# A change to a kernel

A Trainium2 kernel in raw Bass. Each change is traced through the code before it is run; then its result is given, and at the end why.

## The inputs

From the reference program:

~~~python
D_MODEL = 1024
BATCH = 1
SEQ = 256
DEPTH = 1
GRID_W = 64
CTX_LEN = 256
N_HEADS = 4
D_KEY = D_MODEL // 2
D_VAL = D_MODEL
HEAD_K = D_KEY // N_HEADS
HEAD_V = D_VAL // N_HEADS
DECAY_RANK = 16
DECAY_TAU = 16.0
CHUNK = 64
D_CONV = D_MODEL
CONV_W = 3
D_FF = ((-(-8 * D_MODEL // 3)) + 255) // 256 * 256
EPS = 1e-6
IN_SPLITS = (D_KEY, D_KEY, D_VAL, D_VAL, 2 * DECAY_RANK, D_CONV, D_CONV, D_CONV, D_MODEL, D_MODEL)
N_IN = sum(IN_SPLITS)
Q_BLOCK = 128
D_FF_2 = 2816
FFN_RES_WEIGHT = 0.5
ADA_SUBLAYERS = 3
ADA_WIDTH = ADA_SUBLAYERS * 3 * D_MODEL
MLA_HEADS = 8
MLA_Q_RANK = 256
MLA_KV_RANK = 128
MLA_NOPE = 64
MLA_ROPE = 32
MLA_V = 64
ROPE_THETA = 10000.0
CA_HEADS = 8
CA_HEAD_DIM = 64
CA_LEFT_CHUNKS = 8
CA_BAND = CA_LEFT_CHUNKS + 1
MAX_REL_DIST = 256
CA_WIDTH = CA_HEADS * CA_HEAD_DIM
MLA_OUT_WIDTH = MLA_HEADS * MLA_V
W_IN_COLS = MLA_Q_RANK + MLA_KV_RANK + MLA_ROPE + 3 * CA_WIDTH + 2 * D_MODEL
NEG_INF = -1e30
_drawn_inputs = setup_inputs
def setup_inputs(seed=0):
    out = dict(first_inputs(seed))
    for name, value in second_inputs(seed + 1).items():
        if name != "x":
            out[name + "_2"] = value
    return out
def setup_inputs(seed=0):
    import zlib
    import numpy as np
    out = dict(_drawn_inputs(seed))
    spreads = {}
    factors = {'ctx': 2.909,
     'c_ctx': 4.092,
     'b_ada': 4.261,
     'g_mix': 6.292,
     'w_dec_up': 3.168,
     'b_dec': 38.377,
     'g_head': 64.0,
     'g_ffn': 29.118,
     'g_final': 2.794,
     'mla_q_norm_2': 8.0,
     'mla_kv_norm_2': 3.252,
     'rel_bias_2': 4.617,
     'ffn2_norm_2': 3.999}
    for name, (base, spread) in spreads.items():
        noise = np.random.default_rng([zlib.crc32(name.encode()), seed]).standard_normal(out[name].shape)
        drawn = base * np.exp(spread * noise) if base else spread * noise
        out[name] = __import__('jax').numpy.asarray(drawn.astype(out[name].dtype))
    for name, factor in factors.items():
        out[name] = (out[name] * factor).astype(out[name].dtype)
    return out
~~~

## The kernel

This version passes the check below. Parts that the changes do not touch are left out, as marked.

~~~python
import math
from contextlib import ExitStack
import concourse.bass as bass
from concourse import mybir
F32 = mybir.dt.float32
F32R = mybir.dt.float32r
U32 = mybir.dt.uint32
I32 = mybir.dt.int32
ALU = mybir.AluOpType
ACT = mybir.ActivationFunctionType
AX = mybir.AxisListType
P = 128
D = 1024
T = 256
# ... lines 15 to 34 left out
P1 = ([("dd", 0)] + [("k", n) for n in range(2)] + [("v", n) for n in range(4)] + [("q", n) for n in range(2)]
      + [(s, n) for n in range(4) for s in ("cb", "cc", "ch")] + [("g", n) for n in range(4)]
      + [("conv_out", n) for n in range(4)] + [(s, n) for s in ("ga", "gb") for n in range(4)]
# ... lines 38 to 46 left out
U_K, U_V, U_Q, U_CB = (P1.index((s, 0)) for s in ("k", "v", "q", "cb"))
TOKEN_MAJOR = ("v", "g", "mix_out", "ql", "kl", "cv", "out2")
def unit_banks(base, plan):
    banks, held, before = [], {}, []
    for n, (kind, m) in enumerate(plan):
        if n == 0:
            b = [0, 7] if kind == "dd" else [0]
        elif kind in DUAL:
            b = [4, 7] if n % 2 == 0 else [5, 6]
        elif kind in ("uq", "ukv"):
            b = [0, 1, 2, 3]
        elif kind in ("bra", "brb"):
            b = [4, 5] if m % 2 == 0 else [6, 7]
        else:
            b = [4 + n % 2]
        before.append(sorted({held[x] for x in b if x in held}))
        for x in b:
            held[x] = n
        banks.append(b)
    return banks, before
BANKS1, BEFORE1 = unit_banks(0, P1)
BANKS2, BEFORE2 = unit_banks(0, P2)
DVE_EVACS = ("ch", "g", "gla_out", "mix_out", "bra", "brb", "out2")
def evac_counts(plan, start_act, start_dve):
    a, v, out = start_act, start_dve, []
    for kind, _ in plan:
        if kind in DVE_EVACS:
            v += 1
            out.append(("dve", v))
        else:
            a += 1
            out.append(("act", a))
    return out, a, v
EV1, A1, V1 = evac_counts(P1, 0, 0)
EV2, _, _ = evac_counts(P2, A1, V1)
JOBS = []
for _kind in ("mla", "ca"):
    JOBS += [(_kind, 0, (0, 2, 4, 6)), (_kind, 0, (1, 3, 5, 7))]
    JOBS += [(_kind, 1, hs) for hs in ((0, 2), (1, 3), (4, 6), (5, 7))]
NJ = len(JOBS)
ADA = []
for _blk, _col in ((0, 2), (0, 3), (0, 4), (0, 5),
                   (1, 0), (1, 1), (1, 2), (1, 3), (1, 4),
                   (1, 5), (1, 6), (1, 7),
                   (1, 8)):
    ADA += [(_blk, _col * D + 256 * n) for n in range(4)]
NADA1, NADAF, NADA2 = 16, 10, 12
ADA_P2 = NADA1 + 2 * NADAF
ADA_LAST = ADA_P2 + NADA2
ADA_FFN = [n for n in range(len(ADA)) if NADA1 <= n < ADA_P2 or n >= ADA_LAST]
ADA_MIX = [n for n in range(len(ADA)) if n not in ADA_FFN]
ADA_DVE = [n for n in range(len(ADA)) if n in ADA_FFN or ADA_P2 <= n < ADA_P2 + 4]
ADA_POOL = [n for n in range(len(ADA)) if n not in ADA_DVE]
LAST_STEPS = (0, NF - 4, NF - 3, NF - 2)
def ada_pos(n):
    return n if n < NADA1 else n - NADA1 if n < ADA_P2 else n - ADA_P2
GATE_UNITS = [0, 12, 24, 36, 48]
NORM_UNITS = {2: (4, 8), 3: (16, 20), 4: (28, 32), 5: (40, 44)}
VEC = {"g_mix": 0, "g_ffn": 8, "ffn1_norm_2": 16, "mix_norm_2": 24, "ffn2_norm_2": 32,
# ... lines 106 to 111 stand in the diff
    with ExitStack() as ctx:
        def sb(name, shape, dt=F32):
            return ctx.enter_context(nc.sbuf_tensor(name, shape, dt))
        def sem(name):
            return ctx.enter_context(nc.semaphore(name))
        X = sb("X", [P, TT, D])
        raw = [sb(f"raw{i}", [P, KD * UC]) for i in range(RING)]
        whi = [sb(f"whi{i}", [P, KD * UC], F32R) for i in range(RING)]
        wlo = [sb(f"wlo{i}", [P, KD * UC], F32R) for i in range(RING)]
        ada_raw = sb("ada_raw", [P, KD, UC])
        A_both = sb("A_both", [P, KD, 2, T], F32R)
        A_hi, A_lo = A_both[:, :, 0, :], A_both[:, :, 1, :]
        B_hi = sb("B_hi", [P, KD, T], F32R)
        B_lo = sb("B_lo", [P, KD, T], F32R)
        KB = 256
        arena = sb("arena", [P, 87 * KB])
        ones = sb("ones", [P, P])
        twin = [ctx.enter_context(nc.psum_tensor(f"twin{i}", [P, 2, 512], F32)) for i in range(4)]
        bank = [twin[i // 2][:, i % 2, :] for i in range(8)]
        def at(kb, words):
            return arena[:, int(kb * KB):int(kb * KB) + words]
        def at3(kb, *shape):
            n = math.prod(shape)
            v = at(kb, n)
            if len(shape) == 2:
                return v.rearrange("p (a b) -> p a b", a=shape[0])
            if len(shape) == 3:
                return v.rearrange("p (a b c) -> p a b c", a=shape[0], b=shape[1])
            return v
        ident = at(85, P)
        small = int(85.5 * KB)
        used = [0]
        def cols(*shape):
            n = math.prod(shape)
            v = arena[:, small + used[0]:small + used[0] + n]
            used[0] += n
            assert used[0] <= 384
            return v if len(shape) == 1 else v.rearrange("p (a b) -> p a b", a=shape[0])
        vec = cols(80)
        bcol = cols(BROWS)
        c3 = cols(KD, 3)
        shift = cols(2, KD)
        scale = cols(2, KD)
        ss = cols(16)
        rstd = cols(16)
        part8 = cols(8)
        oss = cols(8)
        orstd = cols(8)
        one = cols(1)
        mhalf = cols(4)
        trig = cols(2 * TT * HR)
# ... lines 163 to 247 left out
        dve_evac = sem("dve_evac")
# ... lines 249 to 271 left out
        as_mm = sem("as_mm")
# ... lines 273 to 361 left out
        x_part = sem("x_part")
# ... lines 363 to 375 left out
        def ada_done(n):
            if n in ADA_DVE:
                return ada_mac, KD * (ada_order(n) + 1)
            return ada_sum, ada_order(n) + 1
# ... lines 380 to 396 left out
        def unit_source(kind, n):
            w1, w2 = a["w_in"][0], a["w_in_2"][0]
            first = {"dd": (w1, DD0), "k": (w1, K0), "v": (w1, V0), "q": (w1, Q0), "g": (w1, G0), "cb": (w1, CB0),
                     "cc": (w1, CC0), "ch": (w1, CHH0), "ga": (w1, GA0), "gb": (w1, GB0),
                     "conv_out": (a["w_conv_out"][0], 0), "gla_out": (a["w_gla_out"][0], 0),
# ... lines 402 to 422 left out
        def _(sp):
# ... lines 424 to 429 left out
            def load_ada(n):
                sp.wait_ge(*ada_done(n - 1))
                sp.dma_start(ada_raw[:], ada_source(n)).then_inc(ada_landed, 16)
            def load_ffn(f):
# ... lines 434 to 445 left out
                def step(i, m):
# ... lines 447 to 449 left out
                    if f < 2:
# ... lines 451 to 453 left out
                        if n0 == NADA1 and m == 0:
                            sp.wait_ge(*ada_done(n0 - 1))
# ... lines 456 to 464 left out
                load(u0 + 3 * NF - 1, 0, w_out[:, 2 * (NF - 1):2 * NF, :], 2)
            for s, name in enumerate(("c", "c_ctx", "c_2")):
                src = a[name] if name == "c_ctx" else a[name].rearrange("o n -> (o n)")
                sp.dma_start(craw[:, s, :], src.rearrange("(p k) -> p k", k=KD)).then_inc(c_in, 16)
            for j in range(8):
                if j == 2:
                    for name, r0 in VEC.items():
                        v = a[name]
                        n = math.prod(v.shape) // P
                        src = bass.AP(tensor=v.tensor, offset=0, ap=[[P, n], [1, P]])
                        sp.dma_start(vrows[r0:r0 + n, :], src).then_inc(vec_in, 16)
                    for name, r0, n in (("b_ada", 0, 48), ("b_ada_2", 48, 72)):
                        src = bass.AP(tensor=a[name].tensor, offset=0, ap=[[P, n], [1, P]])
                        sp.dma_start(brows[r0:r0 + n, :], src).then_inc(vec_in, 16)
                sp.dma_start(ada0[j], a["w_ada"][0].rearrange("(p k) n -> p k n", k=KD)[:, :, UC * j:UC * j + UC])\
                    .then_inc(start_ada[j], 16)
                if j == 3:
                    sp.dma_start(ctxX, a["ctx"].rearrange(tok, p=P)).then_inc(x_in[0], 16)
                    sp.dma_start(X[:], a["x"].rearrange(tok, p=P)).then_inc(x_in[1], 16)
            for u, (kind, n) in enumerate(P1):
                load_unit(u, kind, n)
                if (kind, n) == ("gla_out", 0):
                    sp.wait_ge(on_done, 8)
                    sp.dma_start(Xr, a["x"].rearrange(tok, p=P)).then_inc(xr_in, 16)
            load_ffn(0)
            sp.wait_ge(x_ready, 2)
            for q, name in enumerate(("g_final", "final_norm_2")):
                if q == 0:
                    sp.dma_start(finrow[q], a[name].partition_broadcast(P)).then_inc(fin_in, 16)
            rb = a["rel_bias_2"]
            sp.dma_start(U, bass.AP(tensor=rb.tensor, offset=129 * H2, ap=[[H2, P], [1, T * H2]])).then_inc(u_in, 16)
            sp.dma_start(posi.bitcast(I32), a["positions_2"].rearrange("o (t p) -> p (o t)", p=P),
                         allow_slow_non_contiguous=True).then_inc(pos_in, 16)
            load_ffn(1)
            for n2, (kind, n) in enumerate(P2):
                load_unit(BASE_P2 + n2, kind, n)
            load_ffn(2)
            sp.wait_ge(x_ready, 6)
            sp.dma_start(finrow[1], a["final_norm_2"].partition_broadcast(P)).then_inc(fin_in, 16)
            yv = out.rearrange(tok, p=P)
            for t in range(TT):
                sp.wait_ge(out_done, t + 1)
                sp.dma_start(yv[:, t, 0:512], XN[:, t, 0:512]).then_inc(stored, 16)
                sp.wait_ge(out_act, t + 1)
                sp.dma_start(yv[:, t, 512:D], XN[:, t, 512:D]).then_inc(stored, 16)
            sp.wait_ge(stored, 64)
        def hidden_part(v, m):
            return v[:, 2 * (m % 3):2 * (m % 3) + 2, :].rearrange("p a b -> p (a b)")
        def norm_source(n):
            return ctxX if n == 0 else X[:] if n == 1 else XN
        def norm_dest(n):
            return (B_hi, B_lo) if n == 0 else (A_hi, A_lo)
# ... lines 517 to 523 stand in the diff
            return 4 + 4 * (n - 2) + 2 * (k // 4) + k % 2 + 1
        def norm_count(n, k):
            return 8 + 8 * (n - 2) + k + 1
        def low_count(n):
            return 8 * n
        def norm_fp32(n):
            return HF1[n] if n < 2 else HF
        def head_group(n2, half):
            return {6: half, 7: 2 + half, 8: 4 + half, 9: 6 + half}.get(n2)
        def score_bank(j):
            return 3 if j % 2 and j < NJ - 2 else 6
        def job_slot(n2, half):
            return 2 * (n2 - 10) + half if 10 <= n2 < 18 else None
        def gla_pass(g):
            d, p = divmod(g, 2)
            return d, p, [c if d == 0 else NC - 1 - c for c in range(NC)]
        def middle_and_last(d):
            return (CH // 2 - 1, CH - 1) if d == 0 else (CH // 2, 0)
        def state(g, n):
            return Eb[g] if n == 0 else later_S[g % 2][n - 1]
        def kv_order(g, n):
            return 6 * (g // 2) + 2 * n + g % 2 + 1
        def q_order(g):
            return 2 * (g % 2) + g // 2 + 1
        def pair3(v):
            return v.rearrange("p (h t) -> p h t", h=2)
        @block.gpsimd
        def _(pool):
            n_chain = [0]
            def link(ins):
                n_chain[0] += 1
                ins.then_inc(pool_chain, 1)
                pool.wait_ge(pool_chain, n_chain[0])
            def root(dst, src, width):
                link(nc.gpsimd.tensor_scalar(dst, src, 1.0 / width, EPS, ALU.mult, ALU.add))
                return nc.gpsimd.tensor_tensor(dst, dst, mhalf[:, 0:dst.shape[1]], ALU.pow)
            def gate_bias(r):
                blk, c0 = ADA[GATE_UNITS[r]]
                b = a["b_ada"] if blk == 0 else a["b_ada_2"]
                pool.dma_start(GR, b[0, c0:c0 + D].partition_broadcast(P)).then_inc(gr_in, 16)
            def negative_root(dst, src):
                return nc.gpsimd.tensor_tensor(dst, src, mhalf[:, 0:dst.shape[1]], ALU.pow)
            def norm(n):
                for t in range(TT):
                    c = 2 * n + t
                    pool.wait_ge(sq_done, c + 1)
                    root(rstd[:, c:c + 1], ss[:, c:c + 1], D).then_inc(rstd_done, 1)
            def split_norm(n):
                pool.wait_ge(part_done, 1 if n == 2 else 2)
                p0 = PARTIAL[n]
                part = ss[:, p0:p0 + TT]
                link(nc.gpsimd.tensor_scalar(part, part, EPS, None, ALU.add))
# ... lines 576 to 605 left out
            def load_ada(n):
                if n:
                    pool.wait_ge(*ada_done(n - 1))
                else:
                    pool.wait_ge(as_mm, 1)
# ... lines 611 to 627 left out
            nc.gpsimd.memset(ones[:], 1.0)
# ... lines 629 to 681 left out
        def _(act):
# ... lines 683 to 763 left out
            def evac1(u):
                kind, n = P1[u]
                eng, count = EV1[u]
# ... lines 767 to 785 left out
                elif kind == "conv_out":
# ... lines 787 to 848 left out
            def gla_front(u):
                if u == U_K:
# ... lines 851 to 853 left out
                if u == U_K + 1:
# ... lines 855 to 859 left out
                if u == U_V:
                    decays(2)
                    decays(3)
                if u == U_V + 2:
                    for g in range(4):
                        ctx_key_tokens(g)
                if u == U_V + 3:
# ... lines 867 to 1042 left out
                    head_squares()
            partial_squares(2)
            evac1(N1 - 1)
            squares(2)
            modulate(2)
            ffn(0)
            piece_squares(0)
            modulate(3)
            ffn(1)
            piece_squares(1)
            modulate(4)
            second()
            squares(5)
            modulate(5)
            ffn(2)
            piece_squares(2)
            for t in range(TT):
                act.wait_ge(frs_done, 2 + t + 1)
                act.wait_ge(xg_piece, 4 + 2 * t + 2)
                run(XN[:, t, 512:D], xg[:, t, 512:D], scale=rstd[:, 14 + t:15 + t]).then_inc(out_act, 1)
        @block.tensor
        def _(pe):
            def mm(o, l, r, start, stop, **kw):
                return nc.tensor.matmul(o, l, r, start=start, stop=stop, **kw)
            def three(o, w, x, stat_w, first, last, **kw):
                (wh, wl), (xh, xl) = w, x
                for j, (p, q) in enumerate(((wh, xh), (wh, xl), (wl, xh))):
                    l, r = (p, q) if stat_w else (q, p)
                    ins = mm(o, l, r, first and j == 0, last and j == 2, **kw)
                return ins
            def step_product(u, o, x, half, token_major, k, start, w0=None, check=True):
                s = ring(u)
                wh = whi[s][:].rearrange("p (k w) -> p k w", k=KD)
                wl = wlo[s][:].rearrange("p (k w) -> p k w", k=KD)
                ms = slice(P * half, P * half + P)
                if token_major:
                    w, xx = (wh[:, k, :], wl[:, k, :]), (x[0][:, k, ms], x[1][:, k, ms])
                else:
                    ws = ms if w0 is None else slice(w0, w0 + P)
                    w, xx = (wh[:, k, ws], wl[:, k, ws]), (x[0][:, k, :], x[1][:, k, :])
                return three(o, w, xx, not token_major, start, k == KD - 1, skip_group_check=not check)
            def product(u, o, x, half, token_major, w0=None):
                for k in range(KD):
                    ins = step_product(u, o, x, half, token_major, k, k == 0, w0)
                return ins
            def first_product(u, o, x, halves, token_major, low, before, w0=None):
                each = 1 if low is hlo_done and before >= low_count(2) else 2
                for b in range(KD // each):
                    pe.wait_ge(low, before + (2 * b + 2 if low is hlo_done and each == 2 else b + 1))
                    for half in range(halves):
                        for k in range(each * b, each * b + each):
                            ins = step_product(u, o[:, T * half:T * half + T], x, half, token_major, k,
                                               k == 0 and half == 0, w0, False)
                return ins
            A, B = (A_hi, A_lo), (B_hi, B_lo)
            def keep_warm(b, count):
                for _ in range(count):
                    mm(bank[b][:, 0:P], ones[:], ones[:], True, True)
# ... lines 1101 to 1107 stand in the diff
                            pe.wait_ge(xn_done, 2 * n + t + 1)
                        if n == 0 and t == 0 and b == 2:
                            pe.wait_ge(vec_done, 1)
                        if n == 0 and t == 0 and b == 3:
                            pe.wait_ge(ada0_row, 1)
                        if n == 1 and t == 0 and b == 3:
                            pe.wait_ge(h_done, 1)
                        for kk in range(2):
                            k = 2 * b + kk
                            c = T * kk + P * t
                            ins = nc.tensor.transpose(bank[norm_bank(n, b)][:, c:c + P], src[:, t, P * k:P * k + P],
                                                      ident)
                        if t == TT - 1:
                            ins.then_inc(tr_done, 1)
                if n >= 2:
                    keep_warm({2: 4, 5: 5}.get(n, 3), 3)
            def gate(r):
                g0 = GATE_UNITS[r]
                pe.wait_ge(*ada_done(g0 + 3))
                pe.wait_ge(gr_in, 16 * (r + 1))
                for x in range(2):
# ... lines 1129 to 1141 stand in the diff
                    pe.wait_ge(evac_sem[eng], count)
            def decay_products(g):
                d, p, order = gla_pass(g)
                if g == 0:
                    pe.wait_ge(dec_in, 32)
                    pe.wait_ge(consts, 1)
                    pe.wait_ge(act_evac, EV1[0][1])
                if g >= 2:
                    pe.wait_ge(z_min, 2 * (g - 2) + 2)
                for s in range(2):
                    for h in range(2):
                        c = HK * (2 * p + h)
                        ins = mm(bank[2 * (g % 2) + s][:, T * h:T * h + T], wdec[:, d, c:c + HK], ddT[:, 1 - s, :],
                                 True, True)
                    ins.then_inc(zd_mm, 1)
            def turn_keys(g, src, done):
                src = pair3(src)
                for t in range(TT):
                    for h in range(2):
                        c = P * (2 * t + h)
                        ins = nc.tensor.transpose(bank[g][:, c:c + P], src[:, h, P * t:P * t + P], ident)
                ins.then_inc(done, 1)
            def ctx_state(g):
                d, p, order = gla_pass(g)
                pe.wait_ge(ktc_sb, g + 1)
                if g >= 2:
                    pe.wait_ge(s0_ready, g - 1)
                for h in range(2):
                    c = HV * (2 * p + h)
                    for t in range(TT):
                        ins = mm(bank[6 + g % 2][:, HV * h:HV * h + HV], k_tokc[g][:, t, h, :], v_c[:, t, c:c + HV],
                                 t == 0, t == TT - 1)
                ins.then_inc(s0_mm, 1)
            def chunk_state(g, n):
                d, p, order = gla_pass(g)
                c = order[n]
                t, off = c // 2, CH * (c % 2)
                rows = slice(off, off + CH)
                pe.wait_ge(kt_sb, g + 1)
                if n:
                    pe.wait_ge(v_add, kv_order(g, n - 1))
                elif g < 2:
                    pe.wait_ge(s0_ready, g + 3)
                else:
                    pe.wait_ge(sc_ready, g - 1)
                for h in range(2):
                    v0 = HV * (2 * p + h)
                    ins = mm(bank[6 + g % 2][:, HV * h:HV * h + HV], k_tok[g][rows, t, h, :],
                             v_l[rows, t, v0:v0 + HV], True, True)
                ins.then_inc(kv_mm, 1)
            def scores(g):
                d, p, order = gla_pass(g)
                q3, k3 = pair3(Qb[g]), pair3(Lb[g])
                pe.wait_ge(qm_done, q_order(g))
                pe.wait_ge(v_add, kv_order(g, 2))
                for h in range(2):
                    for c in range(NC):
                        for x in range(2):
                            js = CH * c + CH // 2 * x
                            i0, ni = (CH * c, CH) if x == d else (js, CH // 2)
                            r0, c0 = js % P, P * (2 * (c // 2) + h) + i0 % P
                            ins = mm(bank[6 + g % 2][r0:r0 + CH // 2, c0:c0 + ni], k3[:, h, js:js + CH // 2],
                                     q3[:, h, i0:i0 + ni], True, True)
                ins.then_inc(sc_mm, 1)
            def inside_chunks(g):
                d, p, order = gla_pass(g)
                pe.wait_ge(sc_ready, g + 1)
                for t in range(TT):
                    for h in range(2):
                        c = HV * (2 * p + h)
                        mm(bank[2 * t + p][:, HV * h:HV * h + HV], scT[g % 2][:, t, h, :], v_l[:, t, c:c + HV],
                           d == 0 and h == 0, False, skip_group_check=True)
            def between_chunks(g):
                d, p, order = gla_pass(g)
                q3 = pair3(Qb[g])
                pe.wait_ge(s_scaled, kv_order(g, 2))
                for t in range(TT):
                    for h in range(2):
                        for c in (2 * t, 2 * t + 1):
                            S = state(g, order.index(c))
                            off = CH * (c % 2)
                            ins = mm(bank[2 * t + p][off:off + CH, HV * h:HV * h + HV],
                                     q3[:, h, CH * c:CH * c + CH], S[:, HV * h:HV * h + HV], False, True,
# ... lines 1225 to 1241 stand in the diff
                slot = 2 * (u - U_Q) + half
                if slot in (0, 1):
                    pe.wait_ge(act_evac, EV1[U_Q - 1][1])
                    ctx_state(2 * slot)
                    ctx_state(2 * slot + 1)
                if slot in (2, 3, 4):
                    chunk_state(0, slot - 2)
                    chunk_state(1, slot - 2)
                if slot == 5:
                    scores(0)
                    scores(1)
                if slot == 6:
                    inside_chunks(0)
                    inside_chunks(1)
                if slot in (7, 8):
                    between_chunks(slot - 7)
                if slot in (9, 10, 11):
                    chunk_state(2, slot - 9)
                    chunk_state(3, slot - 9)
                if slot == 12:
                    scores(2)
                    scores(3)
                if slot == 13:
                    inside_chunks(2)
                    inside_chunks(3)
                if slot in (14, 15):
                    between_chunks(slot - 12)
            def ffn(f):
                u0, n0 = BASE_FFN[f], NF * f
                def up_step(u, b, half, k):
                    s = ring(u)
                    ws = slice(P * half, P * half + P)
                    wh = whi[s][:].rearrange("p (k w) -> p k w", k=KD)[:, k, ws]
                    wl = wlo[s][:].rearrange("p (k w) -> p k w", k=KD)[:, k, ws]
                    o = bank[b + half]
                    pair = A_both[:, k, :, :].rearrange("p s t -> p (s t)")
                    if k:
                        mm(o[:, 0:T], wl, A_hi[:, k, :], False, False, skip_group_check=True)
                        return mm(o[:], wh, pair, False, k == KD - 1, skip_group_check=True)
                    mm(o[:], wh, pair, True, False, skip_group_check=True)
                    return mm(o[:, 0:T], wl, A_hi[:, k, :], False, False, skip_group_check=True)
                def up(u, i, b):
                    pe.wait_ge(lo_ready, lin(3, i, u + 1))
                    for half in range(2):
                        for k in range(KD):
                            ins = up_step(u, b, half, k)
                    ins.then_inc(unit_used, 1)
                def first_up(u, b, before):
                    for k in range(KD):
                        pe.wait_ge(hlo_done, before + k + 1)
                        for half in range(2):
# ... lines 1293 to 1326 left out
                down(u0 + 2, NF - 1, NF - 1, False, True)
            def second():
                def job(slot):
                    if slot < NJ:
                        kind, t, heads = JOBS[slot]
                        K = P * (t + 1)
                        if slot >= 2:
                            pe.wait_ge(js_sb, slot if slot == NJ - 1 else slot - 1)
                        for x, h in enumerate(heads):
                            if kind == "mla":
                                l, r = qT2[0:QH, h, P * t:P * t + P], kT2[0:QH, h, 0:K]
                            else:
                                rows = slice(64 * (h % 2), 64 * (h % 2) + 64)
                                l, r = caq[rows, h // 2, P * t:P * t + P], cak[rows, h // 2, 0:K]
                            ins = mm(bank[score_bank(slot)][:, K * x:K * x + K], l, r, True, True)
                        ins.then_inc(js_mm, 1)
                    if 2 <= slot < NJ + 2:
                        j = slot - 2
                        pe.wait_ge(jp_done, j + 1)
                        if j:
                            pe.wait_ge(jt_sb, j)
                        for c in range(4):
                            ins = nc.tensor.transpose(bank[7][:, P * c:P * c + P], Pb[j % 2][:, P * c:P * c + P], ident)
                        ins.then_inc(jt_mm, 1)
                    if 3 <= slot < NJ + 3:
                        j = slot - 3
                        kind, t, heads = JOBS[j]
                        pe.wait_ge(jt_sb, j + 1)
                        o = bank[t + 2 * (kind == "ca")]
                        v = vm if kind == "mla" else cav
                        for x, h in enumerate(heads):
                            for kt in range(t + 1):
                                c = P * (x * (t + 1) + kt)
                                ins = mm(o[:, VD * h:VD * h + VD], pT[j % 2][:, c:c + P], v[:, kt, VD * h:VD * h + VD],
                                         kt == 0, kt == t)
                        ins.then_inc(jo_mm, 1)
                def out_group(kk, m):
                    pe.wait_ge(osb_done, kk + 1)
                    b = bank[6] if kk == 0 else bank[m]
                    if kk == 0 and m == 0:
                        pe.wait_ge(js_sb, NJ)
                    if kk == 0 and m == 1:
                        pe.wait_ge(olo_done, 1)
                    o = osb if kk == 0 else osb2
                    for x in range(2):
                        for t in range(TT):
                            f0 = P * (2 * m + x)
                            ins = nc.tensor.transpose(b[:, T * x + P * t:T * x + P * t + P], o[:, t, f0:f0 + P], ident)
                    ins.then_inc(ot_tr, 1)
                for n2, (kind, n) in enumerate(P2):
                    u = BASE_P2 + n2
                    b = BANKS2[n2]
# ... lines 1379 to 1384 stand in the diff
                        k0, nk, w = (0, 2, 768) if kind == "uq" else (2, 1, 1024)
                        pe.wait_ge(lat_lo, 1)
                        wh = whi[s][:, 0:nk * w].rearrange("p (k w) -> p k w", k=nk)
                        wl = wlo[s][:, 0:nk * w].rearrange("p (k w) -> p k w", k=nk)
                        for t in range(TT):
                            ts = slice(P * t, P * t + P)
                            for x in range(2):
                                cs = slice(x * w // 2, (x + 1) * w // 2)
                                for k in range(nk):
                                    ins = three(bank[2 * t + x][:, 0:w // 2], (wh[:, k, cs], wl[:, k, cs]),
                                                (B_hi[:, k0 + k, ts], B_lo[:, k0 + k, ts]), False,
                                                k == 0, k == nk - 1)
                        ins.then_inc(unit_used, 1)
                    elif kind in ("bra", "brb"):
                        kk = kind == "brb"
                        if n == 0 and not kk:
                            pe.wait_ge(jt_sb, NJ)
                        wh = whi[s][:].rearrange("p (k w) -> p k w", k=4)
                        wl = wlo[s][:].rearrange("p (k w) -> p k w", k=4)
                        for m in range(4):
                            for k in range(4):
                                if m == 0 and n == 0 and k % 2 == 0:
                                    pe.wait_ge(olo_done, 2 * kk + k // 2 + 1)
                                cs = slice(P * m, P * m + P)
                                ins = three(bank[b[m // 2]][:, T * (m % 2):T * (m % 2) + T],
                                            (wh[:, k, cs], wl[:, k, cs]),
                                            (B_hi[:, 4 * kk + k, :], B_lo[:, 4 * kk + k, :]), True,
                                            k == 0, k == 3)
                        ins.then_inc(unit_used, 1)
                    else:
                        first = {"ql": (hlo_done, low_count(4)), "out2": (mglo_done, 4)}
                        if kind in first and n == 0:
                            first_product(u, bank[b[0]], A, 2, True, *first[kind]).then_inc(unit_used, 1)
                            continue
                        for half in range(2):
                            o = bank[1][:, 0:T] if half and (kind, n) == ("out2", 3) else \
                                bank[b[0]][:, T * half:T * half + T]
                            ins = product(u, o, A, half, kind in TOKEN_MAJOR)
                            if half:
                                ins.then_inc(unit_used, 1)
                            elif (kind, n) == ("out2", 3):
                                ins.then_inc(half_out, 1)
                            after_half(n2, half, job, out_group)
                    if kind == "ukv":
                        after_half(n2, 0, job, out_group)
                        after_half(n2, 1, job, out_group)
                    if (kind, n) == ("bra", 1):
                        out_group(1, 0)
                        out_group(1, 1)
            def after_half(n2, half, job, out_group):
                if n2 == 3 and half == 0:
                    pe.wait_ge(lat_n, 1)
# ... lines 1437 to 1443 left out
                        ins = nc.tensor.transpose(bank[7][:, P * t:P * t + P], klS[:, t, 0:KVR], ident)
                    ins.then_inc(lat_tr, 1)
                g = head_group(n2, half)
                if g is not None:
                    if g < 4:
                        pe.wait_ge(rope_done, 1)
                    else:
                        pe.wait_ge(rope_done, 2)
                        pe.wait_ge(act_evac, EV2[P2.index(("ukv", 0))][1])
                    if g >= 2:
                        pe.wait_ge(qk_sb, g - 1)
                    else:
                        pe.wait_ge(lat_hi, 1)
                    src = qf if g < 4 else kf
                    for h in range(2):
                        for t in range(TT):
                            c = P * (2 * h + t)
                            ins = nc.tensor.transpose(bank[6 + g % 2][0:QH, c:c + P], src[:, t, 2 * (g % 4) + h, :],
                                                      ident)
                    ins.then_inc(qk_tr, 1)
                slot = job_slot(n2, half)
                if slot is not None:
                    if slot == 0:
                        pe.wait_ge(qk_sb, 8)
                        pe.wait_ge(act_evac, EV2[P2.index(("ukv", 0))][1])
                    job(slot)
                    if slot in (13, 14):
                        out_group(0, slot - 13)
            pe.wait_ge(c_silu, 1)
            for j in range(8):
                if j == 4:
                    pe.wait_ge(ident_done, 1)
                    pe.wait_ge(vec_in, 16 * (len(VEC) + 2))
                    nc.tensor.transpose(bank[6][:, 0:NVEC], vrows[0:NVEC, :], ident[0:NVEC, 0:NVEC])
                    nc.tensor.transpose(bank[6][:, P:P + BROWS], brows[0:BROWS, :], ident[0:BROWS, 0:BROWS])\
                        .then_inc(vec_tr, 1)
                if j == 6:
                    norm(0)
                pe.wait_ge(start_ada[j], 16)
                for k in range(KD):
                    ins = mm(bank[j // 2][0:2, UC * (j % 2):UC * (j % 2) + UC], c3[:, k, 0:2], ada0[j][:, k, :],
                             k == 0, k == KD - 1)
                if j % 2:
                    ins.then_inc(ada0_mm, 1)
            for k in range(16):
                if k % 4 == 0:
                    pe.wait_ge(ada0_row, k // 4 + 1)
                ins = nc.tensor.transpose(bank[7][:, 2 * k:2 * k + 2], arow[:, P * k:P * k + P], ident[0:2, 0:2])
            ins.then_inc(as_mm, 1)
            norm(1)
            for u, (kind, n) in enumerate(P1):
# ... lines 1495 to 1500 stand in the diff
                if kind == "dd":
                    for x, low in ((1, 0), (0, 8)):
                        ins = first_product(u, bank[b[x]], (A, B)[x], 1, False, hlo_done, low, 0)
                    ins.then_inc(unit_used, 1)
                    continue
                first = {"conv_out": (vlo_done, 0), "gla_out": (onlo_done, 0), "mix_out": (mglo_done, 0)}
                if kind in first and n == 0:
                    first_product(u, bank[b[0]], x, 2, kind in TOKEN_MAJOR, *first[kind]).then_inc(unit_used, 1)
                    continue
                for half in range(2):
                    o = bank[1][:, 0:T] if half and (kind, n) == ("mix_out", 3) else \
                        bank[b[0]][:, T * half:T * half + T]
                    ins = product(u, o, x, half, kind in TOKEN_MAJOR)
                    if kind in DUAL:
                        ins = product(u, bank[b[1]][:, T * half:T * half + T], B, half, kind in TOKEN_MAJOR)
                    if half:
                        ins.then_inc(unit_used, 1)
                    elif (kind, n) == ("mix_out", 3):
                        ins.then_inc(half_out, 1)
                    gla(u, half)
                if kind == "ga":
                    pe.wait_ge(gt_done, n + 1)
                    if n >= 2:
                        pe.wait_ge(onlo_done, n - 1)
                    for m in range(2):
                        for t in range(TT):
                            c = T * m + P * t
                            f0 = HV * n + P * m
                            ins = nc.tensor.transpose(bank[6 + n % 2][:, c:c + P], on[:, t, f0:f0 + P], ident)
                    ins.then_inc(ont_tr, 1)
            norm(2)
            ffn(0)
            norm(3)
            ffn(1)
            norm(4)
            second()
            norm(5)
            ffn(2)
        @block.vector
        def _(dve):
            n_chain = [0]
            def link(ins):
                n_chain[0] += 1
                ins.then_inc(dve_chain, 1)
                dve.wait_ge(dve_chain, n_chain[0])
            def tt(o, x, y, op):
                return nc.vector.tensor_tensor(o, x, y, op)
            def ts(o, x, s1, s2, op0, op1=ALU.bypass):
                if s2 is None:
                    return nc.vector.tensor_scalar(o, x, s1, None, op0)
                return nc.vector.tensor_scalar(o, x, s1, s2, op0, op1)
# ... lines 1552 to 1560 left out
            def adapt(n, i, dst, blk):
                s = 0 if blk == 0 else 2
                arrived, count = ada_landing(n)
                dve.wait_ge(arrived, lin(16, i, count))
# ... lines 1565 to 1571 left out
            def columns(n, b, gain, bias0, src):
                dve.wait_ge(as_mm, max(1, n))
# ... lines 1574 to 1686 left out
            def residual(u, n, b, count, old):
# ... lines 1688 to 1694 left out
                dve.wait_ge(dve_evac, count)
# ... lines 1696 to 1758 left out
            def decayed_keys(g):
                d, p = divmod(g, 2)
                dve.wait_ge(act_evac, EV1[U_K + p][1])
# ... lines 1762 to 1799 left out
            def gla_front(u):
                if u == U_K:
# ... lines 1802 to 1805 left out
                if u == U_K + 1:
# ... lines 1807 to 1810 left out
                if u == U_V:
# ... lines 1812 to 1905 left out
            def bias_col(n):
                blk, c0 = ADA[NORM_UNITS[n][0]]
# ... lines 1908 to 2085 left out
            columns(2, column_bank(2), VEC["g_ffn"], bias_col(2), (0,))
# ... lines 2087 to 2089 left out
            columns(3, column_bank(3), VEC["ffn1_norm_2"], bias_col(3), (0,))
# ... lines 2091 to 2094 left out
            columns(4, column_bank(4), VEC["mix_norm_2"], bias_col(4), (0,))
# ... lines 2096 to 2098 left out
            columns(5, column_bank(5), VEC["ffn2_norm_2"], bias_col(5), (0,))
# ... lines 2100 to 2102 left out
def turn_parts():
    left, parts = 2 * math.pi, []
    for _ in range(4):
# ... lines 2106 to 2108 left out
        parts.append(p)
        left -= p
    return parts
# ... lines 2112 to 2131 left out
~~~

## The check

Each version is built for the chip and then run in the instruction-level simulator with its race detector on. The run must end, and the outputs must be finite and agree with the reference within bounds. A version can fail by a data race, a semaphore race, a deadlock, NaN or inf, wrong values, a read of memory that it has not written, or a refusal by the build. The simulator fills memory that was never written with NaN and refuses most reads of bytes that still belong to an earlier tile.

## Change 1, to the kernel above

~~~diff
--- before.py
+++ after.py
@@ -106,6 +106,8 @@
        "b_dec": 40, "w_conv": 48, "mla_q_norm_2": 72, "mla_kv_norm_2": 74}
 NVEC = 75
 PARTIAL = {2: 0, 5: 2}
+SUMS_IN_BUBBLE = {2: (1,), 3: (0, 1), 4: (0, 1), 5: (1,)}
+KEEP_BANK = {2: 5, 3: 6, 5: 6}
 BROWS = 48 + 72
 ADA2_STEP = [1, 3, 5, 7]
 def build(nc, a, out):
@@ -517,7 +519,7 @@
         def norm_bank(n, b):
             return {0: (4, 5, 6, 0), 1: (1, 2, 3, 4), 2: (5, 6, 7, 2), 5: (4, 6, 7, 2)}.get(n, (4, 5, 6, 2))[b]
         def column_bank(n):
-            return 7 if n in (3, 4) else 3
+            return {2: 3, 5: 0}.get(n, 7)
         def gate_bank(r):
             return {0: 6, 3: 2}.get(r, 4)
         def h_count(n, k):
@@ -1101,7 +1103,11 @@
             def norm(n):
                 src = norm_source(n)
                 if n >= 2:
-                    shift_and_scale(n, column_bank(n))
+                    column_sums(n, SUMS_IN_BUBBLE[n])
+                if n in (2, 5):
+                    keep_warm(KEEP_BANK[n], 6)
+                if n == 3:
+                    keep_warm(KEEP_BANK[n], 5)
                 for t in range(TT):
                     for b in range(4):
                         if b == 0:
@@ -1129,13 +1135,17 @@
                     c = UC * ada_pos(g0) + 512 * x
                     ins = mm(bank[gate_bank(r) + x][:], ones[:], acc[:, c:c + 512], True, True)
                 ins.then_inc(gr_mm, 1)
-            def shift_and_scale(n, b):
-                pe.wait_ge(*ada_done(NORM_UNITS[n][1] + 3))
-                for x in range(2):
+            def column_sums(n, parts):
+                b = column_bank(n)
+                for x in parts:
+                    pe.wait_ge(*ada_done(NORM_UNITS[n][x] + 3))
                     for k in range(KD):
+                        if n == 3 and k % 2 == 0:
+                            keep_warm(KEEP_BANK[n], 1)
                         c = UC * ada_pos(NORM_UNITS[n][x]) + P * k
                         ins = mm(bank[b][:, KD * x + k:KD * x + k + 1], acc[:, c:c + P], one, True, True)
-                ins.then_inc(as_mm, 1)
+                if 1 in parts:
+                    ins.then_inc(as_mm, 1)
             def wait_banks(u, before, ev):
                 for v in before:
                     eng, count = ev[v]
@@ -1225,17 +1235,13 @@
                                      skip_group_check=True)
                 ins.then_inc(ox_mm, 1)
             def gla(u, half):
-                if (u, half) == (U_K, 0):
-                    decay_products(0)
-                    decay_products(1)
-                if (u, half) == (U_K + 1, 0):
-                    decay_products(2)
-                    decay_products(3)
-                if (u, half) == (U_V + 2, 0):
+                if u in (U_K, U_K + 1):
+                    decay_products(2 * (u - U_K) + half)
+                if (u, half) == (U_V + 2, 1):
                     pe.wait_ge(ek_done, 4)
                     for g in range(4):
                         turn_keys(g, Eb[g], ktc_tr)
-                if (u, half) == (U_V + 3, 0):
+                if (u, half) == (U_V + 3, 1):
                     for g in range(4):
                         pe.wait_ge(ktc_sb, g + 1)
                         turn_keys(g, Lb[g], kt_tr)
@@ -1379,6 +1385,8 @@
                     s = ring(u)
                     if (kind, n) == ("out2", 0):
                         gate(3)
+                        column_sums(5, (0,))
+                        keep_warm(0, 8)
                     pe.wait_ge(lo_ready, u + 1)
                     wait_banks(n2, BEFORE2[n2], EV2)
                     if kind in ("uq", "ukv"):
@@ -1495,6 +1503,8 @@
                 b = BANKS1[u]
                 if kind == "mix_out" and n == 0:
                     gate(0)
+                if kind == "conv_out" and n == 0:
+                    column_sums(2, (0,))
                 pe.wait_ge(lo_ready, u + 1)
                 wait_banks(u, BEFORE1[u], EV1)
                 x = B if kind in ("conv_out", "gla_out") else A
~~~

### Trace

1. Hunks in order.
- Constants: `SUMS_IN_BUBBLE` says which parts of the column sums norm 2..5 issues; `KEEP_BANK` is {2:5, 3:6, 5:6}.
- `column_bank`: n=2 stays at bank 3, n=3 and 4 stay at 7, n=5 moves from 3 to 0, and n<2 now gives 7.
- `norm`: `column_sums` replaces `shift_and_scale`; warm matmuls go to bank 5 (n=2, six), bank 6 (n=3, five) and bank 6 (n=5, six), ahead of the `xn_done` wait.
- `column_sums`: one `ada_done` wait per part, warm matmuls in bank 6 between columns for n=3, and `as_mm` only when part 1 is present.
- `gla`: `decay_products` is issued one g per half; both `turn_keys` groups move from half 0 to half 1.
- `second`: before out2 0, after `gate(3)`, come `column_sums(5, (0,))` and `keep_warm(0, 8)`.
- P1 loop: before conv_out 0 comes `column_sums(2, (0,))`.

2. Semaphore `as_mm`. The start gives 1 after the sixteen `arow` transposes. The bubble calls pass `(0,)` and do not increment. Norms 2, 3, 4, 5 carry part 1, so the count becomes 2, 3, 4, 5, which is what `dve.wait_ge(as_mm, max(1, n))` expects. Both parts precede the increment in PE program order, and the Trainium skill states that matmuls complete in program order. The counts agree.

3. `decay_products`. With u=U_K: half 0 gives g=0, half 1 gives g=1. With u=U_K+1: g=2, then g=3. `zd_mm` still rises by two per g, in the same g order. g=1 now follows `product(u, o, x, 1, ...)`, whose only weight wait, `lo_ready` u+1, was passed before half 0. g=2 and 3 keep `pe.wait_ge(z_min, 2 * (g - 2) + 2)`, so the reuse of banks 0..3 stays guarded. Nothing printed makes a circle here.

4. `turn_keys`. After (U_V+2, 1), `ek_done` 4 is waited and banks 0..3 are written. After (U_V+3, 1), each g waits `ktc_sb` g+1 before overwriting bank g. Slot 0 (U_Q, half 0) comes later, and `ctx_state` waits `ktc_sb`. The ACT side runs `ctx_key_tokens` in `gla_front(U_V + 2)`; the second group has no dependency on a later PE unit in the printed lines. The order is kept.

5. `column_sums(2, (0,))` at conv_out 0. It waits `ada_done(7)` and writes bank 3 columns 0..7 from `acc` at UC*4 + 128k. Does bank 3 still hold GLA output? `bank[2 * t + p]` uses 0..3 until slot 15, many units earlier. The lines that evacuate it and the Pool schedule of ADA 4..7 are left out, so neither a race nor a deadlock can be asserted. Are the columns preserved until norm 2? conv_out and gla_out use banks 4/5; ga and gb use whichever of 4..7 `unit_banks` gives; `ont_tr` transposes use 6/7; gate 0 uses 6/7; mix_out 3's second half uses bank 1. No printed write hits bank 3. At norm 2, part 1 goes to columns 8..15; `first_mm` clears bits and not data, so columns 0..7 survive.

6. `keep_warm(5, 6)` at norm 2. mix_out alternates banks 4 and 5. The closing warm matmul of norm 2 uses bank 4 and the first transposes go to bank 5, which fits mix_out 3 in bank 4 and mix_out 2 in bank 5. mix_out is evacuated by DVE. The wait at mix_out 3 covers the earlier holder of bank 4, mix_out 1, not mix_out 2. The warm matmuls come before `pe.wait_ge(xn_done, 2 * n + t + 1)`, and `ada_done(11)` is a Pool count. Is DVE's read of bank 5 ordered ahead of them? `lo_ready` could do it indirectly, but its producer is left out. An ordering hole is possible here; in time, the whole of mix_out 3 (48 matmuls) lies between.

7. Norm 3. Columns for both parts go to bank 7 and warm matmuls to bank 6, so they do not touch each other. The last `down` consumes hidden values from the up banks, though the bank list in `ffn` is left out. Bank 7 was already written at this spot without an `xn_done` wait. No fault is shown. Norm 4 changes nothing of substance.

8. Norm 5, warm bank 6. Bank 6 last held a bra/brb output. out2 0 waited `mglo_done`, which depends on those evacuations, and out2 itself uses 4/5 and 1. Unlike norm 2, the bank is not a recent out2 bank.

9. Bubble before out2 0, the first call. `column_sums(5, (0,))` has b = `column_bank(5)` = 0 and x=0, and writes `bank[b][:, KD * x + k:KD * x + k + 1]`. For k=0 that is bank 0 column 0; k=4, column 4; k=7, column 7. Bank 0 was last used by `out_group(1, 0)`, whose result brb consumed after its `olo_done` waits, so the write itself looks ordered.

10. The next line is `keep_warm(0, 8)`. Its body is `mm(bank[b][:, 0:P], ones[:], ones[:], True, True)` with b=0. That writes bank 0 columns 0..127, on all 128 partitions. With `start=True` it overwrites. `ones` is memset to 1.0, so each element becomes 128.0, eight times over. Columns 0..7, holding the sums of ADA units 40..43, are now 128.0.

11. Are they rebuilt? `norm(5)` calls `column_sums(5, SUMS_IN_BUBBLE[5])` with (1,): only x=1 runs, writing columns 8..15 from units 44..47. No other call has part 0 for n=5. Then `as_mm` reaches 5 and DVE runs `columns(5, column_bank(5), ..., bias_col(5), (0,))` on bank 0. The inner lines are left out, but this bank is the only destination of the shift sums, and `bias_col` starts from `NORM_UNITS[n][0]`, the same part. Part 0 is therefore 128 plus bias instead of the computed shift.

12. Would a wait or a race hide this? All writers are PE matmuls in issue order, so the loss happens on every schedule and is no race. The bytes were written, so it is not an uninitialised read. The value 128 is finite; the modulated input of the last FFN is off by about 128 in every channel, feeds SiLU and products that remain finite, and passes through gate and final norm to the output. The operands match those of existing `keep_warm` calls, so the build has no new reason to refuse.

13. Weighing. The clobbered shift columns of norm 5 are certain on every schedule and corrupt the last FFN. The unguarded warm write to bank 5 at norm 2 comes earlier in the run, but rests on left-out lines for whether DVE's read is ordered; it is the main rival (a data race). The forecast is finite but wrong outputs.

Verdict before the run: it gives wrong values (chance of passing: 3 in 100).

### Result

The version failed with a data race.

~~~text
PsumBankConflict: PSUM bank conflict (core 0): PE WRITE(twin2) and the earlier DVE READ(twin2) both use PSUM bank 5, partitions 0-31, and nothing orders them: the earlier instruction is DVE instruction #235 and engine PE is only synchronized with DVE instructions through #232.
Prior Instruction I-9297 : DVE TensorTensor wait:S[x_part]>=1 out=[dt.float32@arena_set+20736:[[22272, 128], [1, 512]]] in=[dt.float32@twin2_set+512:[[1024, 128], [1, 512]], dt.float32@arena_set+5632:[[22272, 128], [0, 2], [1, 256]]] op=AluOpType.mult  update:S[dve_evac]++1
Current Instruction I-5317 :  PE Matmult out=[dt.float32@twin2_set+512:[[1024, 128], [1, 128]]] in=[dt.float32@ones_set:[[128, 128], [1, 128]], dt.float32@ones_set:[[128, 128], [1, 128]]] start_tensor_calc=True stop_tensor_calc=True tile_size=(128, 128) tile_position=(0, 0) 
~~~

## Trying a fix

Step 6 holds: PE's bank 5 write is `keep_warm(5, 6)`; DVE #235 is `mix_out` 2's read, past #232. The warm matmuls must wait for its `dve_evac` count. Steps 9 to 11 hold too: `keep_warm(0, 8)` must precede `column_sums(5, (0,))`, keeping the sums.

~~~diff
--- before.py
+++ after.py
@@ -1105,4 +1105,6 @@
                 if n >= 2:
                     column_sums(n, SUMS_IN_BUBBLE[n])
+                if n == 2:
+                    pe.wait_ge(dve_evac, EV1[P1.index(("mix_out", 2))][1])
                 if n in (2, 5):
                     keep_warm(KEEP_BANK[n], 6)
@@ -1386,6 +1388,6 @@
                     if (kind, n) == ("out2", 0):
                         gate(3)
+                        keep_warm(0, 8)
                         column_sums(5, (0,))
-                        keep_warm(0, 8)
                     pe.wait_ge(lo_ready, u + 1)
                     wait_banks(n2, BEFORE2[n2], EV2)
~~~

The reading DVE instruction itself increments `dve_evac`, so the new wait orders bank 5. It should not deadlock, since the first transposes of norm 2 already need the finished residual through `xn_done`. The swap leaves the sums in columns 0..7 of bank 0. Remaining risk: reads of bank 6 at norms 3 and 5, or of bank 0 before out2, that rest on left-out lines. The likelier outcome is a pass. Chance of passing: 82 in 100.

The patched version passed the check.

The pass shows the race gone and the outputs within bounds; the patched version was not run on a chip. The wait cures the race at the price of an overlap: norm 2's opening warm matmuls no longer run beside that DVE read. That the read is `mix_out` 2's, and the forecast's `xn_done` argument, rest partly on left-out lines. The swap puts the eight warm matmuls ahead of norm 5's sums; no run tested it alone.

## Why change 1 failed

The deciding rule is in the Trainium skill's PSUM page: accesses by two engines to one bank and quadrant must be ordered. Before the change no warm matmul stood there; bank 5 was first written by the transposes, guarded by `xn_done`.

On a chip, an overlap raises `PSUM_COLLISION` and corrupts the read. The write also overwrites 128 columns still to be read.

The second fault needs no overlap: matmuls complete in program order, and one with `start=True` overwrites what it addresses.

The trace in hindsight. Step 6 found the exact pair, then let it go: "in time, the whole of mix_out 3 (48 matmuls) lies between". Elapsed matmuls order nothing. Listing PE's waits after mix_out 2 would have shown that no printed wait covers the read: `BEFORE1` supplies the old holder of bank 4, `ada_done(11)` comes from Pool, and `xn_done` stands below the new line. `lo_ready` stayed open, since its producer is left out, and the message shows that it did not cover the read.

Step 13 ranked the certain clobber first, although a missing order is reported by the race detector whatever the timing, and norm 2 runs long before out2 0.

The second fault is real by the code, as steps 9 to 11 hold. The patched version does not have it. Its effect on the outputs, including step 12's "about 128", was not run.

To carry over. When a dummy matmul is put ahead of a wait, name the last read or write by each other engine of the PSUM bank and quadrants that it writes, and the PE wait that covers that access, directly or through other engines; a wait that covers only a neighbouring bank's access, or a long stretch of PE work, does not count. Check also that its columns hold no result still to be read.
